# Hybrid layer with stick-breaking, matrix-memory and cross attention, and gated FFN

A Trainium2 kernel in Tile, and a series of changes to it. Each change is traced through the code, then its result is given.

The kernel normalises the memory and the reversed input, splits operands into F32R high and low parts, and forms most large products from three matmuls each in PSUM (`mm3`). Three branches follow: stick-breaking attention in `sb_attn`, a chunked matrix memory in `ml_chunk` that runs from chunk 7 to 0, and cross attention in `xa_attn`; their outputs go to `y_d` in DRAM. A gated merge, the output projection and a convolutional FFN finish the layer. SBUF tiles share slots by tag, with counts from `BUFS` or `bufs=`, and the four PSUM tags have two banks each. Semaphores are generated from the reads and writes of each tile, and a tile waits at its first write until a slot of its tag is free.

## The inputs

The reference program's inputs, by name, type and shape:

~~~text
x: float32 [1, 1024, 1024]
mem: float32 [1, 256, 1024]
g_mix: float32 [1, 1024]
w_in: float32 [1, 1024, 7176]
ml_conv_w: float32 [1, 4, 1024]
ml_conv_b: float32 [1, 1024]
ml_b_i: float32 [1, 4]
ml_b_f: float32 [1, 4]
ml_g_out: float32 [1, 4, 128]
g_mem: float32 [1, 1024]
w_mem_kv: float32 [1, 1024, 1024]
xa_g_q: float32 [1, 128]
xa_g_k: float32 [1, 128]
w_sb_out: float32 [1, 512, 1024]
w_ml_out: float32 [1, 512, 1024]
w_xa_out: float32 [1, 512, 1024]
w_o: float32 [1, 1024, 1024]
g_ffn: float32 [1, 1024]
w_up: float32 [1, 1024, 5632]
ff_conv_w: float32 [1, 3, 5632]
ff_conv_b: float32 [1, 5632]
w_down: float32 [1, 2816, 1024]
~~~

## The kernel

This version passes the check below.

~~~python
import math
from contextlib import ExitStack
import concourse.bass as bass
import concourse.tile as tile
from concourse import mybir
from concourse.masks import make_identity
from concourse._compat import with_exitstack
F32 = mybir.dt.float32
F32R = mybir.dt.float32r
AF = mybir.ActivationFunctionType
ALU = mybir.AluOpType
AX = mybir.AxisListType
PSUM = bass.MemoryType.PSUM
DRAM = bass.MemoryType.DRAM
P = 128
D = 1024
S = 1024
HALF = 512
KT = D // P
NMEM = 256
SBH, SBD = 8, 64
MLH, MLD = 4, 128
XAH, XAD = 4, 128
DFF = 2816
NF = DFF // P
NCH = S // P
EPS = 1e-6
NEG = -1.0
C_GMIX, C_GMEM, C_GFFN, C_CW, C_CB, C_GOUT, C_GQ, C_GK, C_FW, C_FB, C_BI, C_BF, C_END = (
    0, 8, 16, 24, 56, 64, 68, 69, 70, 202, 246, 247, 248)
T_SBQ, T_SBK, T_MLQ, T_MLK, T_MLO, T_XAQ, T_GATE = 0, 4, 8, 12, 16, 20, 24
@with_exitstack
def tile_hybrid_layer(ctx: ExitStack, tc: tile.TileContext, xT, memT, vecs, w_t, w_n, w_kv, w_if,
                      w_br, w_o, w_up, w_dn, outT):
    nc = tc.nc
    const = ctx.enter_context(tc.tile_pool(name="const", bufs=1))
    sb = ctx.enter_context(tc.tile_pool(name="sb", bufs=1))
    ps = ctx.enter_context(tc.tile_pool(name="ps", bufs=2, space=PSUM))
    dr = ctx.enter_context(tc.tile_pool(name="dr", bufs=1, space=DRAM))
    uid = [0]
    def nm(s):
        uid[0] += 1
        return f"{s}_{uid[0]}"
    BUFS = {"h": 16, "pg": 16, "sf": 4, "xk": 1, "xv": 1, "raw": 2, "whi": 2, "wlo": 2, "hf": 8,
            "mw": 1, "sm": 24}
    def T(shape, tag, dt=F32, bufs=None):
        return sb.tile(shape, dt, tag=tag, name=nm(tag), bufs=bufs or BUFS[tag])
    def page(tag="pg", dt=F32):
        return T([P, S], tag, dt)
    def half(dt=F32):
        return T([P, HALF], "hf", dt)
    def small(n, p=P):
        return T([p, n], "sm")
    def bank(tag):
        return ps.tile([P, HALF], F32, tag=tag, name=nm("ps_" + tag), bufs=2)
    def dtile(shape, name):
        return dr.tile(shape, F32, tag=name, name=name)
    def hs(h):
        return slice(h * HALF, (h + 1) * HALF)
    def ts(t):
        return slice(t * P, (t + 1) * P)
    ident = const.tile([P, P], F32, tag="ident", name="ident")
    make_identity(nc, ident)
    ones = const.tile([P, P], F32, tag="ones", name="ones")
    nc.vector.memset(ones, 1.0)
    nhalf = const.tile([P, 8], F32, tag="nhalf", name="nhalf")
    nc.vector.memset(nhalf, -0.5)
    vec = const.tile([P, C_END], F32, tag="vec", name="vec")
    def col(i, n=1):
        return vec[:, i:i + n]
    def split(src, hi, lo, eng=None):
        nc.scalar.activation(hi, src, AF.Copy)
        (eng or nc.vector).tensor_sub(lo, src, hi.bitcast(F32))
    def wsplit(src, tag=None):
        raw = T([P, S], "raw")
        nc.sync.dma_start(raw, src)
        hi = T([P, S], tag or "whi", F32R)
        lo = T([P, S], tag or "wlo", F32R)
        split(raw, hi, lo)
        return hi, lo
    def mm3(out, lh, ll, rh, rl, start, stop):
        nc.tensor.matmul(out, lh, rh, start=start, stop=False)
        nc.tensor.matmul(out, lh, rl, start=False, stop=False)
        nc.tensor.matmul(out, ll, rh, start=False, stop=stop)
    def rstd_cols(ps_cols, n, width):
        c = small(8)[:, :n]
        nc.vector.tensor_scalar(c, ps_cols, 1.0 / width, EPS, op0=ALU.mult, op1=ALU.add)
        r = small(8)[:, :n]
        nc.gpsimd.tensor_tensor(r, c, nhalf[:, :n], op=ALU.pow)
        return r
    def rstd_rows(acc, n):
        nt = n // P
        pc = bank("tr")
        for t in range(nt):
            nc.tensor.matmul(pc[:, t:t + 1], acc[:, ts(t)], ones[:, :1], start=True, stop=True)
        r = rstd_cols(pc[:, :nt], nt, D)
        dg = half()
        for t in range(nt):
            nc.vector.tensor_scalar(dg[:, ts(t)], ident, r[:, t:t + 1], None, op0=ALU.mult)
        pb = bank("tr")
        nc.tensor.matmul(pb[:, :n], ones, dg[:, :n], start=True, stop=True)
        return pb[:, :n]
    def norm_split(src, g, rows, hi, lo):
        n = src.shape[-1]
        t = half()[:, :n]
        nc.vector.scalar_tensor_tensor(t, src, g, rows, op0=ALU.mult, op1=ALU.mult)
        split(t, hi, lo)
    nc.sync.dma_start(vec, vecs)
    mraw = [page() for _ in range(2)]
    for i in range(2):
        nc.sync.dma_start(mraw[i].rearrange("p (k m) -> p k m", k=4),
                          memT[4 * i:4 * i + 4].rearrange("k p m -> p k m"))
    msq = [page() for _ in range(2)]
    for i in range(2):
        nc.scalar.activation(msq[i], mraw[i], AF.Square)
    nc.vector.tensor_add(msq[0], msq[0], msq[1])
    nc.vector.tensor_add(msq[0][:, :512], msq[0][:, :512], msq[0][:, 512:])
    nc.vector.tensor_add(msq[0][:, :256], msq[0][:, :256], msq[0][:, 256:512])
    mrow = rstd_rows(msq[0][:, :NMEM], NMEM)
    mh = [page(dt=F32R) for _ in range(2)]
    ml = [page(dt=F32R) for _ in range(2)]
    for k in range(KT):
        c = slice((k % 4) * NMEM, (k % 4 + 1) * NMEM)
        norm_split(mraw[k // 4][:, c], col(C_GMEM + k), mrow, mh[k // 4][:, c], ml[k // 4][:, c])
    gqk = const.tile([P, 1], F32, tag="gqk", name="gqk")
    nc.vector.tensor_mul(gqk, col(C_GQ), col(C_GK))
    xk = T([P, XAH, NMEM], "xk", bufs=1)
    xv = T([P, 2, XAH * XAD], "xv", bufs=1)
    for which in range(2):
        pm = [bank("pj") for _ in range(2)]
        for b in range(4):
            wh, wl = wsplit(w_kv[which, b])
            for m in range(2):
                for kk in range(2):
                    k = 2 * b + kk
                    c = slice((k % 4) * NMEM + m * P, (k % 4) * NMEM + (m + 1) * P)
                    mm3(pm[m], mh[k // 4][:, c], ml[k // 4][:, c], wh[:, hs(kk)], wl[:, hs(kk)],
                        k == 0, k == KT - 1)
        for m in range(2):
            if which == 1:
                nc.scalar.activation(xv[:, m, :], pm[m], AF.Copy)
                continue
            ss = small(8)
            junk = half()
            for h in range(XAH):
                nc.scalar.activation(junk[:, ts(h)], pm[m][:, ts(h)], AF.Square,
                                     accum_out=ss[:, h:h + 1])
            r = rstd_cols(ss[:, :XAH], XAH, XAD)
            kn = half()
            for h in range(XAH):
                nc.vector.tensor_scalar(kn[:, ts(h)], pm[m][:, ts(h)], r[:, h:h + 1], None, op0=ALU.mult)
            pt = bank("tr")
            for h in range(XAH):
                nc.tensor.transpose(pt[:, ts(h)], kn[:, ts(h)], ident)
            nc.vector.tensor_scalar(xk[:, :, ts(m)], pt.rearrange("p (h m) -> p h m", h=XAH),
                                    gqk, None, op0=ALU.mult)
    hh = [page("h", F32R) for _ in range(KT)]
    hl = [page("h", F32R) for _ in range(KT)]
    for h in (1, 0):
        xr = []
        for i in range(4):
            t = page()
            nc.sync.dma_start(t.rearrange("p (k r) -> p k r", k=2),
                              xT[2 * i:2 * i + 2, :, hs(h)].rearrange("k p r -> p k r"))
            xr.append(t)
        acc = page()
        nc.scalar.activation(acc, xr[0], AF.Square)
        for i in range(1, 4):
            sq = page()
            nc.scalar.activation(sq, xr[i], AF.Square)
            nc.vector.tensor_add(acc, acc, sq)
        nc.vector.tensor_add(acc[:, :HALF], acc[:, :HALF], acc[:, HALF:])
        rows = rstd_rows(acc[:, :HALF], HALF)
        for k in range(KT):
            norm_split(xr[k // 2][:, hs(k % 2)], col(C_GMIX + k), rows, hh[k][:, hs(h)], hl[k][:, hs(h)])
    def proj(src, rh, rl, consume, halves=(1, 0), tag="pj"):
        wh, wl = wsplit(src)
        for h in halves:
            p = bank(tag() if callable(tag) else tag)
            for k in range(KT):
                mm3(p, wh[:, ts(k)], wl[:, ts(k)], rh[k][:, hs(h)], rl[k][:, hs(h)], k == 0, k == KT - 1)
            consume(h, p)
    def proj_in(i, consume):
        proj(w_t[i], hh, hl, consume)
    def proj_nat(which, consume):
        ws = [wsplit(w_n[which, b], "pg") for b in range(4)]
        for t in range(NCH - 1, -1, -1):
            p = bank("pj")
            for k in range(KT):
                wh, wl = ws[k // 2]
                mm3(p, hh[k][:, ts(t)], hl[k][:, ts(t)], wh[:, hs(k % 2)], wl[:, hs(k % 2)],
                    k == 0, k == KT - 1)
            consume(t, p)
    def sb_qk(p):
        qs = [page(dt=F32R) for _ in range(2)]
        ks = [page(dt=F32R) for _ in range(2)]
        kl = page(dt=F32R)
        A, B = slice(0, 64), slice(64, 128)
        def eq(h, b):
            c = hs(h)
            nc.scalar.activation(qs[0][A, c], b[A], AF.Copy)
            nc.scalar.activation(qs[1][B, c], b[B], AF.Copy)
            nc.vector.tensor_sub(qs[0][B, c], b[A], qs[0][A, c].bitcast(F32))
            nc.vector.tensor_sub(qs[1][A, c], b[B], qs[1][B, c].bitcast(F32))
        def ek(h, b):
            c = hs(h)
            nc.scalar.activation(ks[0][A, c], b[A], AF.Copy)
            nc.scalar.activation(ks[1][B, c], b[B], AF.Copy)
            nc.scalar.activation(ks[0][B, c], b[A], AF.Copy)
            nc.scalar.activation(ks[1][A, c], b[B], AF.Copy)
            nc.vector.tensor_sub(kl[A, c], b[A], ks[0][A, c].bitcast(F32))
            nc.vector.tensor_sub(kl[B, c], b[B], ks[1][B, c].bitcast(F32))
        proj_in(T_SBQ + p, eq)
        proj_in(T_SBK + p, ek)
        return qs, ks, kl
    y_d = [dtile([4, P, S], f"y{b}_d") for b in range(3)]
    def store_y(b, j, h, src_ps):
        t = half()
        nc.scalar.activation(t, src_ps, AF.Copy)
        nc.sync.dma_start(y_d[b][j, :, hs(h)], t)
    def sb_attn(p, st):
        qs, ks, kl = st
        pv = None
        for rb in range(NCH - 1, -1, -1):
            n = (NCH - rb) * P
            nb = n // P
            if rb % 4 == 3:
                pv = bank("pv")
            sg, F = [], []
            for a in range(2):
                g, f = page("sf"), page("sf")
                for o in range(0, n, HALF):
                    w = min(HALF, n - o)
                    z = bank("z")
                    c = slice(rb * P + o, rb * P + o + w)
                    nc.tensor.matmul(z[:, :w], qs[a][:, ts(rb)], ks[a][:, c], start=True, stop=False)
                    q = slice(64 * a, 64 * a + 64)
                    nc.tensor.matmul(z[:, :w], qs[a][q, ts(rb)], kl[q, c], start=False, stop=True)
                    nc.scalar.activation(f[:, o:o + w], z[:, :w], AF.Sigmoid, scale=-0.125)
                    nc.scalar.activation(g[:, o:o + w], z[:, :w], AF.Sigmoid, scale=0.125)
                nc.gpsimd.affine_select(out=f[:, :P], in_=f[:, :P], pattern=[[1, P]], compare_op=ALU.is_gt,
                                        fill=1.0, base=0, channel_multiplier=-1)
                nc.gpsimd.affine_select(out=g[:, :P], in_=g[:, :P], pattern=[[1, P]], compare_op=ALU.is_gt,
                                        fill=0.0, base=0, channel_multiplier=-1)
                nc.vector.tensor_tensor_scan(f[:, :n], f[:, :n], f[:, :n], 1.0, op0=ALU.mult, op1=ALU.bypass)
                nc.vector.tensor_mul(g[:, 1:n], g[:, 1:n], f[:, 0:n - 1])
                sg.append(g)
            for o in range(0, nb, 4):
                m = min(4, nb - o)
                wt = []
                for a in range(2):
                    pt = bank("tr")
                    for j in range(m):
                        nc.tensor.transpose(pt[:, ts(j)], sg[a][:, ts(o + j)], ident)
                    t = half()
                    nc.scalar.activation(t[:, :m * P], pt[:, :m * P], AF.Copy)
                    wt.append(t)
                for j in range(m):
                    s = rb + o + j
                    for a in range(2):
                        nc.tensor.matmul(
                            pv[64 * a:64 * a + 64, ts(rb % 4)],
                            sbv[s // 2][:, s % 2, (2 * p + a) * 64:(2 * p + a + 1) * 64],
                            wt[a][:, ts(j)], start=(o + j == 0), stop=(o + j == nb - 1))
            if rb % 4 == 0:
                store_y(0, p, rb // 4, pv)
    st = sb_qk(0)
    sbv = [T([P, 2, HALF], "pg") for _ in range(4)]
    def ev_sbv(t, p):
        nc.scalar.activation(sbv[t // 2][:, t % 2, :], p, AF.Copy)
    proj_nat(0, ev_sbv)
    wraw = T([P, KT, 8], "hf")
    nc.sync.dma_start(wraw, w_if.rearrange("p (k n) -> p k n", n=8))
    wif = T([P, KT, P], "pg", F32R)
    nc.vector.memset(wif.bitcast(F32), 0.0)
    for g in range(2):
        src = wraw[:, :, 4 * g:4 * g + 4]
        hi = wif[:, :, 32 * g:32 * g + 4]
        nc.scalar.activation(hi, src, AF.Copy)
        nc.vector.tensor_sub(wif[:, :, 64 + 32 * g:68 + 32 * g], src, hi.bitcast(F32))
    if_d = dtile([2, MLH, S], "if_d")
    for h in (1, 0):
        p = bank("pj")
        for k in range(KT):
            nc.tensor.matmul(p[:100], wif[:, k, :100], hh[k][:, hs(h)], start=(k == 0), stop=False)
            nc.tensor.matmul(p[:100], wif[:, k, :100], hl[k][:, hs(h)], start=False, stop=(k == KT - 1))
        for g in range(2):
            a, b = half(), half()
            nc.scalar.activation(a[:MLH], p[64 + 32 * g:68 + 32 * g], AF.Copy)
            nc.vector.scalar_tensor_tensor(b[:MLH], p[32 * g:32 * g + 4], vec[:MLH, C_BI + g:C_BI + g + 1],
                                           a[:MLH], op0=ALU.add, op1=ALU.add)
            nc.sync.dma_start(if_d[g, :, hs(h)], b[:MLH])
    R = NCH * MLH
    def rows_tile():
        return T([R, P], "hf")
    gi, gf = rows_tile(), rows_tile()
    for g, t in ((0, gi), (1, gf)):
        nc.sync.dma_start(t, if_d[g].rearrange("h (c t) -> c h t", t=P))
    e = rows_tile()
    nc.scalar.activation(e, gf, AF.Abs)
    nc.scalar.activation(e, e, AF.Exp, scale=-1.0)
    u = rows_tile()
    nc.vector.tensor_scalar(u, e, 1.0, None, op0=ALU.add)
    lu = rows_tile()
    nc.scalar.activation(lu, u, AF.Ln)
    nc.vector.scalar_tensor_tensor(e, u, 1.0, e, op0=ALU.subtract, op1=ALU.subtract)
    nc.vector.reciprocal(u, u)
    nc.vector.tensor_mul(e, e, u)
    nc.vector.tensor_sub(lu, lu, e)
    bcur = rows_tile()
    nc.vector.scalar_tensor_tensor(bcur, gf, 0.0, lu, op0=ALU.min, op1=ALU.subtract)
    def suffix(cur, op):
        s = 1
        while s < P:
            nxt = rows_tile()
            nc.vector.tensor_tensor(nxt[:, :P - s], cur[:, :P - s], cur[:, s:], op=op)
            nc.vector.tensor_copy(nxt[:, P - s:], cur[:, P - s:])
            cur = nxt
            s *= 2
        return cur
    bcum = suffix(bcur, ALU.add)
    ga = T([R, P], "ga", bufs=1)
    nc.vector.tensor_sub(ga, gi, bcum)
    amax = suffix(ga, ALU.max)
    bl_d = dtile([2, R], "bl_d")
    nc.sync.dma_start(bl_d[0].rearrange("(r o) -> r o", o=1), bcum[:, 0:1])
    nc.sync.dma_start(bl_d[1].rearrange("(r o) -> r o", o=1), amax[:, 0:1])
    last = small(16, MLH)
    for g in range(2):
        nc.sync.dma_start(last[:, 8 * g:8 * g + 8].rearrange("h (c o) -> h c o", o=1),
                          bl_d[g].rearrange("(c h o) -> h c o", h=MLH, o=1))
    mp = small(8, MLH)
    nc.vector.memset(mp, 0.0)
    for c in range(NCH - 1, 0, -1):
        nc.vector.tensor_scalar(mp[:, c - 1:c], mp[:, c:c + 1], last[:, 8 + c:9 + c], last[:, c:c + 1],
                                op0=ALU.max, op1=ALU.add)
    mp_d = dtile([NCH, MLH], "mp_d")
    nc.sync.dma_start(mp_d.rearrange("c (h o) -> h c o", o=1), mp.rearrange("h (c o) -> h c o", o=1))
    mprev = small(1, R)
    nc.sync.dma_start(mprev, mp_d.rearrange("c (h o) -> (c h) o", o=1))
    gm = T([R, P], "gm", bufs=1)
    nc.vector.tensor_scalar(gm, amax, mprev, -1.0, op0=ALU.max, op1=ALU.mult)
    ge = rows_tile()
    nc.scalar.activation(ge, gm, AF.Exp, bias=mprev)
    gw = rows_tile()
    nc.scalar.activation(gw, ga, AF.Exp, bias=gm[:, 0:1])
    gfl = rows_tile()
    nc.vector.tensor_sub(gfl, gm, bcum)
    nc.scalar.activation(gfl, gfl, AF.Exp)
    me_d = dtile([2, R, P], "me_d")
    nc.sync.dma_start(me_d[0], gm)
    nc.sync.dma_start(me_d[1], ge)
    pt = bank("tr")
    for i, t in enumerate((ga, gw, gfl)):
        nc.tensor.transpose(pt[:, i * R:(i + 1) * R], t, ident[:R, :R])
    cols = const.tile([P, 3, R], F32, tag="cols", name="cols")
    nc.vector.tensor_copy(cols.rearrange("p a r -> p (a r)"), pt[:, :3 * R])
    for p in range(4):
        sb_attn(p, st)
        if p < 3:
            st = sb_qk(p + 1)
    KAP = (0.5, 0.5 / math.sqrt(MLD))
    cw = const.tile([P, 40], F32, tag="cw", name="cw")
    for g in range(2):
        for a, b, n in ((0, C_CW, 16), (32, C_CB, 4)):
            nc.vector.tensor_scalar(cw[:, a + g * n:a + (g + 1) * n], col(b + g * n, n), KAP[g], None,
                                    op0=ALU.mult)
    def conv(h, p, taps, bias, out, halo):
        n = len(taps)
        nc.scalar.activation(out, p, AF.Identity, bias=bias, scale=taps[0])
        for s in range(1, n):
            nc.vector.scalar_tensor_tensor(out[:, :HALF - s], p[:, s:], taps[s], out[:, :HALF - s],
                                           op0=ALU.mult, op1=ALU.add)
        if h == 1:
            nc.vector.tensor_copy(halo[:, :n - 1], p[:, :n - 1])
        else:
            for s in range(1, n):
                nc.vector.scalar_tensor_tensor(out[:, HALF - s:], halo[:, :s], taps[s], out[:, HALF - s:],
                                               op0=ALU.mult, op1=ALU.add)
    def ml_qk(i):
        out = page()
        g = i // 4
        halo = small(4)
        taps = [cw[:, 4 * i + 3 - s:4 * i + 4 - s] for s in range(4)]
        def ev(h, p):
            y, th = half(), half()
            conv(h, p, taps, cw[:, 32 + i:33 + i], y, halo)
            nc.scalar.activation(th, y, AF.Tanh, scale=0.5 / KAP[g])
            nc.vector.scalar_tensor_tensor(out[:, hs(h)], th, 1.0, y, op0=ALU.add, op1=ALU.mult)
        proj_in(T_MLQ + i, ev)
        return out
    def ml_o(j):
        out = page("sf")
        def ev(h, p):
            c = hs(h)
            nc.scalar.activation(out[:, c], p, AF.Tanh, scale=0.5)
            nc.vector.tensor_scalar(out[:, c], out[:, c], 1.0, 0.5, op0=ALU.add, op1=ALU.mult)
        proj_in(T_MLO + j, ev)
        return out
    def ml_chunk(g, c, q, k, o, state):
        hd = (2 * g, 2 * g + 1)
        me = T([P, 2, 2, P], "hf")
        for i in range(2):
            nc.sync.dma_start(me[:, i].rearrange("p h t -> p (h t)"),
                              me_d[i, 4 * c + 2 * g:4 * c + 2 * g + 2].rearrange("h t -> (h t)")
                              .partition_broadcast(P))
        nc.gpsimd.affine_select(out=me[:, 0], in_=me[:, 0], pattern=[[0, 2], [-1, P]], compare_op=ALU.is_ge,
                                fill=-1e30, base=0, channel_multiplier=1)
        dt_ = T([P, 2, P], "mwd", bufs=2)
        qt = T([P, 2, P], "mwq", bufs=2)
        for i, h in enumerate(hd):
            r = 4 * c + h
            nc.scalar.activation(dt_[:, i], me[:, 0, i], AF.Exp, bias=cols[:, 0, r:r + 1])
            nc.gpsimd.tensor_mul(qt[:, i], q[i][:, ts(c)], me[:, 1, i])
        pz = bank("z")
        for i in range(2):
            nc.tensor.matmul(pz[:, ts(i)], k[i][:, ts(c)], q[i][:, ts(c)], start=True, stop=True)
        nc.vector.tensor_mul(dt_.rearrange("p h t -> p (h t)"), dt_.rearrange("p h t -> p (h t)"), pz[:, :2 * P])
        vx = vext[c // 2]
        pn = bank("pv")
        first = state[0] is None
        for i, h in enumerate(hd):
            o_ = pn[:, i * 129:(i + 1) * 129]
            if not first:
                nc.tensor.matmul(o_, qt[:, i], state[0][:, i], start=True, stop=False)
            nc.tensor.matmul(o_, dt_[:, i], vx[:, c % 2, h], start=first, stop=True)
        if c > 0:
            kw = T([P, 2, P], "mwk", bufs=2)
            pk = bank("tr")
            for i, h in enumerate(hd):
                nc.tensor.transpose(pk[:, ts(i)], k[i][:, ts(c)], ident)
            for i, h in enumerate(hd):
                r = 4 * c + h
                nc.vector.tensor_scalar(kw[:, i], pk[:, ts(i)], cols[:, 1, r:r + 1], None, op0=ALU.mult)
            pst = bank("z")
            for i, h in enumerate(hd):
                nc.tensor.matmul(pst[:, i * 129:(i + 1) * 129], kw[:, i], vx[:, c % 2, h], start=True, stop=True)
            new = T([P, 2, 129], "mst", bufs=2)
            for i in range(2):
                s_ = pst[:, i * 129:(i + 1) * 129]
                if first:
                    nc.vector.tensor_copy(new[:, i], s_)
                else:
                    nc.vector.scalar_tensor_tensor(new[:, i], state[0][:, i], me[:, 1, i, 0:1], s_,
                                                   op0=ALU.mult, op1=ALU.add)
            state[0] = new
        pn2 = pn[:, :258].rearrange("p (h v) -> p h v", h=2)
        rd = small(2)
        r0 = 4 * c + 2 * g
        nc.vector.scalar_tensor_tensor(rd, pn2[:, :, 128], -1.0, cols[:, 2, r0:r0 + 2],
                                       op0=ALU.mult, op1=ALU.max)
        nc.vector.tensor_tensor(rd, rd, pn2[:, :, 128], op=ALU.max)
        nc.vector.reciprocal(rd, rd)
        ss = small(2)
        yn = T([P, 2, P], "mwy", bufs=2)
        for i in range(2):
            nc.scalar.activation(yn[:, i], pn2[:, i, :P], AF.Square, scale=rd[:, i:i + 1],
                                 accum_out=ss[:, i:i + 1])
        rr = rstd_cols(ss, 2, MLD)
        for i in range(2):
            nc.vector.tensor_scalar(yn[:, i], pn2[:, i, :P], rd[:, i:i + 1], rr[:, i:i + 1],
                                    op0=ALU.mult, op1=ALU.mult)
        py = bank("tr")
        for i in range(2):
            nc.tensor.transpose(py[:, ts(i)], yn[:, i], ident)
        for i, h in enumerate(hd):
            nc.vector.scalar_tensor_tensor(o[i][:, ts(c)], py[:, ts(i)], col(C_GOUT + h), o[i][:, ts(c)],
                                           op0=ALU.mult, op1=ALU.mult)
    def ml_group_in(g):
        q = [ml_qk(2 * g + i) for i in range(2)]
        k = [ml_qk(4 + 2 * g + i) for i in range(2)]
        return q, k
    def ml_group(g, q, k, o):
        state = [None]
        for c in range(NCH - 1, -1, -1):
            ml_chunk(g, c, q, k, o, state)
        for i in range(2):
            nc.sync.dma_start(y_d[1][2 * g + i], o[i])
    qk = ml_group_in(0)
    vext = [T([P, 2, MLH, 129], "pg") for _ in range(4)]
    for t in vext:
        nc.vector.memset(t[:, :, :, 128:129], 1.0)
    def ev_v(t, p):
        nc.scalar.activation(vext[t // 2][:, t % 2, :, :P], p.rearrange("p (h v) -> p h v", h=MLH), AF.Copy)
    proj_nat(1, ev_v)
    o0 = [ml_o(i) for i in range(2)]
    ml_group(0, *qk, o0)
    qk = ml_group_in(1)
    o1 = [ml_o(2 + i) for i in range(2)]
    def xa_q(h):
        out = page()
        pc = bank("z")
        def ev(hf, p):
            nc.scalar.activation(out[:, hs(hf)], p, AF.Copy)
            sq = half()
            nc.scalar.activation(sq, p, AF.Square)
            for t in range(4):
                nc.tensor.matmul(pc[:, 4 * hf + t:4 * hf + t + 1], sq[:, ts(t)], ones[:, :1],
                                 start=True, stop=True)
        proj_in(T_XAQ + h, ev)
        r = rstd_cols(pc[:, :8], 8, XAD)
        rs = small(8)
        nc.vector.tensor_scalar(rs, r, 1.0 / math.sqrt(XAD), None, op0=ALU.mult)
        return out, rs
    def xa_attn(h, q, rs):
        for hf in (1, 0):
            pts = [bank("tr") for _ in range(2)]
            for t2 in range(2):
                z = bank("z")
                t0 = 4 * hf + 2 * t2
                for i in range(2):
                    nc.tensor.matmul(z[:, i * NMEM:(i + 1) * NMEM], q[:, ts(t0 + i)], xk[:, h, :],
                                     start=True, stop=True)
                mx, sm = small(2), small(2)
                nc.vector.reduce_max(mx, z.rearrange("p (t m) -> p t m", t=2), axis=AX.X)
                nc.vector.scalar_tensor_tensor(mx, mx, -1.0, rs[:, t0:t0 + 2], op0=ALU.mult, op1=ALU.mult)
                pr = half()
                for i in range(2):
                    c = slice(i * NMEM, (i + 1) * NMEM)
                    nc.scalar.activation(pr[:, c], z[:, c], AF.Exp, bias=mx[:, i:i + 1],
                                         scale=rs[:, t0 + i:t0 + i + 1], accum_out=sm[:, i:i + 1])
                nc.vector.reciprocal(sm, sm)
                for i in range(2):
                    c = slice(i * NMEM, (i + 1) * NMEM)
                    nc.vector.tensor_scalar(pr[:, c], pr[:, c], sm[:, i:i + 1], None, op0=ALU.mult)
                for i in range(2):
                    for m in range(2):
                        nc.tensor.transpose(pts[m][:, ts(2 * t2 + i)],
                                            pr[:, i * NMEM + m * P:i * NMEM + (m + 1) * P], ident)
            pv = bank("pv")
            for m in range(2):
                pT = half()
                nc.scalar.activation(pT, pts[m], AF.Copy)
                nc.tensor.matmul(pv, xv[:, m, ts(h)], pT, start=(m == 0), stop=(m == 1))
            store_y(2, h, hf, pv)
    ml_group(1, *qk, o1)
    for h in range(XAH):
        xa_attn(h, *xa_q(h))
    merged = [page() for _ in range(KT)]
    for b in range(3):
        ys = [wsplit(y_d[b][j], "pg") for j in range(4)]
        for n in range(KT):
            th = {}
            def ev(h, p):
                th[h] = half()
                nc.scalar.activation(th[h], p, AF.Tanh, scale=0.5)
            proj_in(T_GATE + 8 * b + n, ev)
            if n % 2 == 0:
                wh, wl = wsplit(w_br[b, n // 2])
            for h in (1, 0):
                p = bank("pj")
                for j in range(4):
                    c = slice(((n % 2) * 4 + j) * P, ((n % 2) * 4 + j + 1) * P)
                    mm3(p, wh[:, c], wl[:, c], ys[j][0][:, hs(h)], ys[j][1][:, hs(h)], j == 0, j == 3)
                dst = merged[n][:, hs(h)]
                if b == 0:
                    nc.vector.scalar_tensor_tensor(dst, th[h], 1.0, p, op0=ALU.add, op1=ALU.mult)
                else:
                    nc.vector.scalar_tensor_tensor(th[h], th[h], 1.0, p, op0=ALU.add, op1=ALU.mult)
                    nc.vector.tensor_add(dst, dst, th[h])
    m_hi = [page("h", F32R) for _ in range(KT)]
    m_lo = [page("h", F32R) for _ in range(KT)]
    for h in (1, 0):
        for n in range(KT):
            split(merged[n][:, hs(h)], m_hi[n][:, hs(h)], m_lo[n][:, hs(h)])
    x1_d = dtile([KT, P, S], "x1_d")
    h2h = [page(dt=F32R) for _ in range(KT)]
    h2l = [page(dt=F32R) for _ in range(KT)]
    for h in (1, 0):
        x1p, x1s = [], []
        acc = half()
        def ev(d):
            def f(h, p):
                xr = half()
                nc.sync.dma_start(xr, xT[d, :, hs(h)])
                if d % 2 == 0:
                    x1p.append(page("sf"))
                x1 = x1p[d // 2][:, hs(d % 2)]
                nc.vector.scalar_tensor_tensor(x1, p, 0.5, xr, op0=ALU.mult, op1=ALU.add)
                nc.sync.dma_start(x1_d[d, :, hs(h)], x1)
                x1s.append(x1)
                if d == 0:
                    nc.scalar.activation(acc, x1, AF.Square)
                else:
                    nc.scalar.activation(xr, x1, AF.Square)
                    nc.vector.tensor_add(acc, acc, xr)
            return f
        for d in range(KT):
            proj(w_o[d], m_hi, m_lo, ev(d), halves=(h,))
        rows = rstd_rows(acc, HALF)
        for k in range(KT):
            norm_split(x1s[k], col(C_GFFN + k), rows, h2h[k][:, hs(h)], h2l[k][:, hs(h)])
    cyc = [0]
    def any_bank():
        cyc[0] += 1
        return ("pj", "z", "tr", "pv")[cyc[0] % 4]
    def ffn_up(f):
        ys = {}
        act = page("h" if f < 16 else ("sf" if f < 20 else ("xk" if f < 21 else "xv")))
        for g in range(2):
            i = g * NF + f
            halo = small(4)
            taps = [col(C_FW + 3 * i + 2 - s) for s in range(3)]
            def ev(h, p):
                y = half()
                conv(h, p, taps, col(C_FB + i), y, halo)
                if g == 0:
                    ys[h] = y
                else:
                    nc.scalar.activation(y, y, AF.Silu)
                    nc.vector.tensor_mul(act[:, hs(h)], y, ys[h])
            proj(w_up[i], h2h, h2l, ev, tag=any_bank)
        return act
    acts = [ffn_up(f) for f in range(NF)]
    for dh in range(2):
        pb = [bank(t) for _ in range(2) for t in ("pj", "z", "tr", "pv")]
        for f2 in range(NF // 2):
            wh, wl = wsplit(w_dn[dh, f2])
            for ff in range(2):
                f = 2 * f2 + ff
                ah, al = page(dt=F32R), page(dt=F32R)
                split(acts[f], ah, al)
                for d in range(4):
                    c = slice(ff * HALF + d * P, ff * HALF + (d + 1) * P)
                    for h in range(2):
                        mm3(pb[2 * d + h], wh[:, c], wl[:, c], ah[:, hs(h)], al[:, hs(h)], f == 0, f == NF - 1)
        for d in range(4):
            for h in range(2):
                dd = 4 * dh + d
                t = half()
                nc.sync.dma_start(t, x1_d[dd, :, hs(h)])
                nc.vector.tensor_add(t, t, pb[2 * d + h])
                nc.sync.dma_start(outT[dd, :, hs(h)], t)
def _lay_out(inp):
    import numpy as np
    f = {k: np.asarray(v) for k, v in inp.items()}
    def tiles(w):
        n = w.shape[1] // P
        return w.reshape(KT, P, n, P).transpose(2, 1, 0, 3).reshape(n, P, KT * P)
    def wide(w):
        return w.reshape(4, 2, P, HALF).transpose(0, 2, 1, 3).reshape(4, P, 2 * HALF)
    def cols(v):
        return v.reshape(-1, P).T
    a = {}
    a["xT"] = f["x"][0][::-1].T.reshape(KT, P, S)
    a["memT"] = f["mem"][0].T.reshape(KT, P, NMEM)
    w = f["w_in"][0]
    o = [0]
    for n in (512, 512, 512, 512, 512, 512, 512, 4, 4, 512, 3072):
        o.append(o[-1] + n)
    sbq, sbk, sbv, mlq, mlk, mlv, mlo, mli, mlf, xaq, gate = (w[:, o[i]:o[i + 1]] for i in range(11))
    a["w_t"] = np.concatenate([tiles(t) for t in (sbq, sbk, mlq, mlk, mlo, xaq, gate)])
    a["w_n"] = np.stack([wide(sbv), wide(mlv)])
    kv = f["w_mem_kv"][0]
    a["w_kv"] = np.stack([wide(kv[:, :512]), wide(kv[:, 512:])])
    a["w_if"] = np.concatenate([mli, mlf], axis=1).reshape(KT, P, 8).transpose(1, 0, 2).reshape(P, KT * 8)
    a["w_br"] = np.stack([
        f[n][0].reshape(4, P, 4, 2, P).transpose(2, 1, 3, 0, 4).reshape(4, P, S)
        for n in ("w_sb_out", "w_ml_out", "w_xa_out")])
    a["w_o"] = tiles(f["w_o"][0])
    a["w_up"] = tiles(f["w_up"][0])
    a["w_dn"] = f["w_down"][0].reshape(NF // 2, 2, P, 2, HALF).transpose(3, 0, 2, 1, 4).reshape(2, NF // 2, P, S)
    z = np.zeros((P, C_END), np.float32)
    z[:, C_GMIX:C_GMIX + 8] = cols(f["g_mix"][0])
    z[:, C_GMEM:C_GMEM + 8] = cols(f["g_mem"][0])
    z[:, C_GFFN:C_GFFN + 8] = cols(f["g_ffn"][0])
    z[:, C_CW:C_CW + 32] = f["ml_conv_w"][0].T.reshape(8, P, 4).transpose(1, 0, 2).reshape(P, 32)
    z[:, C_CB:C_CB + 8] = cols(f["ml_conv_b"][0])
    z[:, C_GOUT:C_GOUT + 4] = f["ml_g_out"][0].T
    z[:, C_GQ] = f["xa_g_q"][0]
    z[:, C_GK] = f["xa_g_k"][0]
    z[:, C_FW:C_FW + 132] = f["ff_conv_w"][0].T.reshape(44, P, 3).transpose(1, 0, 2).reshape(P, 132)
    z[:, C_FB:C_FB + 44] = cols(f["ff_conv_b"][0])
    z[:MLH, C_BI] = f["ml_b_i"][0]
    z[:MLH, C_BF] = f["ml_b_f"][0]
    a["vecs"] = z
    return {k: np.ascontiguousarray(v) for k, v in a.items()}
_ARGS = ("xT", "memT", "vecs", "w_t", "w_n", "w_kv", "w_if", "w_br", "w_o", "w_up", "w_dn")
def kernel(**inputs):
    import numpy as np
    import concourse.bacc as bacc
    from concourse.bass_utils import run_bass_kernel_spmd
    nc = bacc.Bacc("TRN2", target_bir_lowering=False, num_devices=1)
    laid = _lay_out(inputs)
    arrays, args = {}, []
    for name in _ARGS:
        v = laid[name]
        arrays[f"in_{name}_dram"] = v
        args.append(nc.dram_tensor(f"in_{name}_dram", v.shape, mybir.dt.from_np(v.dtype), kind="ExternalInput").ap())
    args.append(nc.dram_tensor("out_0_dram", (KT, P, S), F32, kind="ExternalOutput").ap())
    with tile.TileContext(nc) as tc:
        tile_hybrid_layer(tc, *args)
    r = run_bass_kernel_spmd(nc, [arrays], core_ids=[0])
    o = r.results[0]["out_0_dram"].reshape(D, S)
    return np.ascontiguousarray(o.T[::-1])[None]
~~~

## The check

Each version is built for the chip and then run in the instruction-level simulator with its race detector on. The run must end, and the outputs must be finite and agree with the reference within bounds. A version can fail by a data race (a PSUM bank conflict among them), a semaphore race, a deadlock, NaN or inf, wrong values, a read of memory that it has not written, or a refusal by the build. The simulator fills memory that was never written with NaN and refuses most reads of bytes that still belong to an earlier tile. Tile gives a tile its slot at its first write; tiles of one tag take their slots in the order in which the code first writes them, while other ready work may be reordered; a deadlock over slots is found when the kernel is built.

## Change 1, to the kernel above

~~~diff
--- before.py
+++ after.py
@@ -292,7 +292,7 @@
             nc.sync.dma_start(if_d[g, :, hs(h)], b[:MLH])
     R = NCH * MLH
     def rows_tile():
-        return T([R, P], "hf")
+        return T([R, P], "mw")
     gi, gf = rows_tile(), rows_tile()
     for g, t in ((0, gi), (1, gf)):
         nc.sync.dma_start(t, if_d[g].rearrange("h (c t) -> c h t", t=P))
@@ -406,8 +406,8 @@
                               .partition_broadcast(P))
         nc.gpsimd.affine_select(out=me[:, 0], in_=me[:, 0], pattern=[[0, 2], [-1, P]], compare_op=ALU.is_ge,
                                 fill=-1e30, base=0, channel_multiplier=1)
-        dt_ = T([P, 2, P], "mwd", bufs=2)
-        qt = T([P, 2, P], "mwq", bufs=2)
+        dt_ = T([P, 2, P], "mw")
+        qt = T([P, 2, P], "mw")
         for i, h in enumerate(hd):
             r = 4 * c + h
             nc.scalar.activation(dt_[:, i], me[:, 0, i], AF.Exp, bias=cols[:, 0, r:r + 1])
@@ -425,7 +425,7 @@
                 nc.tensor.matmul(o_, qt[:, i], state[0][:, i], start=True, stop=False)
             nc.tensor.matmul(o_, dt_[:, i], vx[:, c % 2, h], start=first, stop=True)
         if c > 0:
-            kw = T([P, 2, P], "mwk", bufs=2)
+            kw = T([P, 2, P], "mw")
             pk = bank("tr")
             for i, h in enumerate(hd):
                 nc.tensor.transpose(pk[:, ts(i)], k[i][:, ts(c)], ident)
@@ -452,7 +452,7 @@
         nc.vector.tensor_tensor(rd, rd, pn2[:, :, 128], op=ALU.max)
         nc.vector.reciprocal(rd, rd)
         ss = small(2)
-        yn = T([P, 2, P], "mwy", bufs=2)
+        yn = T([P, 2, P], "mw")
         for i in range(2):
             nc.scalar.activation(yn[:, i], pn2[:, i, :P], AF.Square, scale=rd[:, i:i + 1],
                                  accum_out=ss[:, i:i + 1])
@@ -489,7 +489,7 @@
     o1 = [ml_o(2 + i) for i in range(2)]
     def xa_q(h):
         out = page()
-        pc = bank("z")
+        pc = bank("pv")
         def ev(hf, p):
             nc.scalar.activation(out[:, hs(hf)], p, AF.Copy)
             sq = half()
@@ -536,28 +536,49 @@
     ml_group(1, *qk, o1)
     for h in range(XAH):
         xa_attn(h, *xa_q(h))
+    NG = 12
+    gate_d = dtile([NG, P, S], "gate_d")
+    def gate(i, store):
+        th = {}
+        def ev(h, p):
+            th[h] = half()
+            nc.scalar.activation(th[h], p, AF.Tanh, scale=0.5)
+            if store:
+                nc.sync.dma_start(gate_d[i, :, hs(h)], th[h])
+        proj_in(T_GATE + i, ev)
+        return th
+    for i in range(NG):
+        gate(i, True)
     merged = [page() for _ in range(KT)]
-    for b in range(3):
-        ys = [wsplit(y_d[b][j], "pg") for j in range(4)]
-        for n in range(KT):
-            th = {}
-            def ev(h, p):
-                th[h] = half()
-                nc.scalar.activation(th[h], p, AF.Tanh, scale=0.5)
-            proj_in(T_GATE + 8 * b + n, ev)
-            if n % 2 == 0:
-                wh, wl = wsplit(w_br[b, n // 2])
-            for h in (1, 0):
-                p = bank("pj")
-                for j in range(4):
-                    c = slice(((n % 2) * 4 + j) * P, ((n % 2) * 4 + j + 1) * P)
-                    mm3(p, wh[:, c], wl[:, c], ys[j][0][:, hs(h)], ys[j][1][:, hs(h)], j == 0, j == 3)
-                dst = merged[n][:, hs(h)]
-                if b == 0:
-                    nc.vector.scalar_tensor_tensor(dst, th[h], 1.0, p, op0=ALU.add, op1=ALU.mult)
-                else:
-                    nc.vector.scalar_tensor_tensor(th[h], th[h], 1.0, p, op0=ALU.add, op1=ALU.mult)
-                    nc.vector.tensor_add(dst, dst, th[h])
+    def get_gate(i):
+        if i >= NG:
+            return gate(i, False)
+        th = {}
+        for h in (1, 0):
+            th[h] = half()
+            nc.sync.dma_start(th[h], gate_d[i, :, hs(h)])
+        return th
+    ths = {0: get_gate(0)}
+    for i in range(3 * KT):
+        b, n = i // KT, i % KT
+        if i + 1 < 3 * KT:
+            ths[i + 1] = get_gate(i + 1)
+        if n == 0:
+            ys = [wsplit(y_d[b][j], "pg") for j in range(4)]
+        if n % 2 == 0:
+            wh, wl = wsplit(w_br[b, n // 2])
+        th = ths.pop(i)
+        for h in (1, 0):
+            p = bank("pj")
+            for j in range(4):
+                c = slice(((n % 2) * 4 + j) * P, ((n % 2) * 4 + j + 1) * P)
+                mm3(p, wh[:, c], wl[:, c], ys[j][0][:, hs(h)], ys[j][1][:, hs(h)], j == 0, j == 3)
+            dst = merged[n][:, hs(h)]
+            if b == 0:
+                nc.vector.scalar_tensor_tensor(dst, th[h], 1.0, p, op0=ALU.add, op1=ALU.mult)
+            else:
+                nc.vector.scalar_tensor_tensor(th[h], th[h], 1.0, p, op0=ALU.add, op1=ALU.mult)
+                nc.vector.tensor_add(dst, dst, th[h])
     m_hi = [page("h", F32R) for _ in range(KT)]
     m_lo = [page("h", F32R) for _ in range(KT)]
     for h in (1, 0):
~~~

The change moves `rows_tile`, `dt_`, `qt`, `kw` and `yn` to tag `mw`, puts `pc` in bank `pv`, and reads twelve gates back from `gate_d` with a one-step prefetch. Two things are to be checked: whether the slots that `BUFS` gives `mw` cover all its tiles alive at once, and whether the `hf` slots cover the gates in `ths` beside the other halves.

`BUFS` gives `mw` one slot. `gi` and `gf` are loaded from `if_d` in that order, so `gi` takes it. The last reader of `gi` is `nc.vector.tensor_sub(ga, gi, bcum)`; `bcum` is `suffix(bcur, ALU.add)`, and `bcur` is computed from `gf`. The circle closes: the load of `gf` waits for the slot of `gi`, that slot waits for the `tensor_sub`, the `tensor_sub` waits for `bcum`, and `bcum` waits for `gf`. Two tiles must live together in one slot.

`dt_` and `qt` would close a second circle: from the second chunk on, `dt_` holds the slot until its matmul into `pn`, which follows the matmul of `qt` in the same group. `ml_chunk` reads `me_d` and `cols`, both made from the row tiles, so the first circle is met first.

`ths` holds gates `i` and `i + 1`, two halves each: 4 of the 8 `hf` slots, and the merge loop makes no other halves. That place holds, but the load of `gf` never starts.

Verdict: it deadlocks.

Result: the version deadlocked.

~~~text
DeadlockException: Deadlock detected!
Tile ps_z_228_1113 (needed by I-1114, InstMatmult from kernel.py::236) is waiting for a slot of tag 'z' of pool 'ps' (bufs=2); all of that tag's slots are held by ps_z_218_1073, ps_z_225_1100.
Tile sf_216_1071 (needed by I-1077, InstActivation from kernel.py::240) is waiting for a slot of tag 'sf' of pool 'sb' (bufs=4); all of that tag's slots are held by sf_203_1022, sf_206_1035, sf_213_1058, sf_217_1072.
Tile mw_174_924 (needed by I-926, InstDMACopy from kernel.py::298) is waiting for a slot of tag 'mw' of pool 'sb' (bufs=1); all of that tag's slots are held by mw_173_923.
[cut]
~~~

## Change 2, to the kernel above

~~~diff
--- before.py
+++ after.py
@@ -452,7 +452,7 @@
         nc.vector.tensor_tensor(rd, rd, pn2[:, :, 128], op=ALU.max)
         nc.vector.reciprocal(rd, rd)
         ss = small(2)
-        yn = T([P, 2, P], "mwy", bufs=2)
+        yn = T([P, 2, P], "mw")
         for i in range(2):
             nc.scalar.activation(yn[:, i], pn2[:, i, :P], AF.Square, scale=rd[:, i:i + 1],
                                  accum_out=ss[:, i:i + 1])
~~~

The change moves `yn` in `ml_chunk` from tag `mwy` with two buffers to tag `mw`, whose count comes from `BUFS`. Two things are to be checked: whether the transposes into `py` can finish with one `yn` before the next chunk's first write needs its slot, and whether no other tile alive at that time holds a slot of `mw`.

`yn` is first written by the `AF.Square` activation, rewritten by `tensor_scalar` with `rr`, and last read by `nc.tensor.transpose(py[:, ts(i)], yn[:, i], ident)`. Those transposes need `rd`, `rr` and a bank of `tr`, which has two. Ahead of `py` in that tag stand this chunk's `pk`, freed once `kw` is written, and the previous chunk's `py`, freed by the write of `o[i]`. Nothing in that chain reads a tile of the next chunk, so the next `AF.Square` waits for the transposes and then receives the slot. One buffer costs overlap only.

`BUFS` has `"mw": 1`, and `yn` is the only tile with that tag: `rows_tile` takes `hf`, the other SBUF tiles made in the chunk take `hf`, `sm`, `mwd`, `mwq`, `mwk` and `mst`, and `ga` and `gm` have their own tags. One `yn` per chunk therefore meets one slot, 16 times over two groups. A `[P, 2, P]` tile is 1 KiB per partition, so the pool shrinks from two such slots to one.

Verdict: it passes the check.

Result: the version passed the check.

## Change 3, on top of change 2

~~~diff
--- before.py
+++ after.py
@@ -42,7 +42,7 @@
         uid[0] += 1
         return f"{s}_{uid[0]}"
     BUFS = {"h": 16, "pg": 16, "sf": 4, "xk": 1, "xv": 1, "raw": 2, "whi": 2, "wlo": 2, "hf": 8,
-            "mw": 1, "sm": 24}
+            "mw": 8, "sm": 24}
     def T(shape, tag, dt=F32, bufs=None):
         return sb.tile(shape, dt, tag=tag, name=nm(tag), bufs=bufs or BUFS[tag])
     def page(tag="pg", dt=F32):
@@ -292,7 +292,7 @@
             nc.sync.dma_start(if_d[g, :, hs(h)], b[:MLH])
     R = NCH * MLH
     def rows_tile():
-        return T([R, P], "hf")
+        return T([R, P], "mw")
     gi, gf = rows_tile(), rows_tile()
     for g, t in ((0, gi), (1, gf)):
         nc.sync.dma_start(t, if_d[g].rearrange("h (c t) -> c h t", t=P))
@@ -406,8 +406,8 @@
                               .partition_broadcast(P))
         nc.gpsimd.affine_select(out=me[:, 0], in_=me[:, 0], pattern=[[0, 2], [-1, P]], compare_op=ALU.is_ge,
                                 fill=-1e30, base=0, channel_multiplier=1)
-        dt_ = T([P, 2, P], "mwd", bufs=2)
-        qt = T([P, 2, P], "mwq", bufs=2)
+        dt_ = T([P, 2, P], "mw")
+        qt = T([P, 2, P], "mw")
         for i, h in enumerate(hd):
             r = 4 * c + h
             nc.scalar.activation(dt_[:, i], me[:, 0, i], AF.Exp, bias=cols[:, 0, r:r + 1])
@@ -425,7 +425,7 @@
                 nc.tensor.matmul(o_, qt[:, i], state[0][:, i], start=True, stop=False)
             nc.tensor.matmul(o_, dt_[:, i], vx[:, c % 2, h], start=first, stop=True)
         if c > 0:
-            kw = T([P, 2, P], "mwk", bufs=2)
+            kw = T([P, 2, P], "mw")
             pk = bank("tr")
             for i, h in enumerate(hd):
                 nc.tensor.transpose(pk[:, ts(i)], k[i][:, ts(c)], ident)
@@ -489,7 +489,7 @@
     o1 = [ml_o(2 + i) for i in range(2)]
     def xa_q(h):
         out = page()
-        pc = bank("z")
+        pc = bank("pv")
         def ev(hf, p):
             nc.scalar.activation(out[:, hs(hf)], p, AF.Copy)
             sq = half()
@@ -536,28 +536,49 @@
     ml_group(1, *qk, o1)
     for h in range(XAH):
         xa_attn(h, *xa_q(h))
+    NG = 12
+    gate_d = dtile([NG, P, S], "gate_d")
+    def gate(i, store):
+        th = {}
+        def ev(h, p):
+            th[h] = half()
+            nc.scalar.activation(th[h], p, AF.Tanh, scale=0.5)
+            if store:
+                nc.sync.dma_start(gate_d[i, :, hs(h)], th[h])
+        proj_in(T_GATE + i, ev)
+        return th
+    for i in range(NG):
+        gate(i, True)
     merged = [page() for _ in range(KT)]
-    for b in range(3):
-        ys = [wsplit(y_d[b][j], "pg") for j in range(4)]
-        for n in range(KT):
-            th = {}
-            def ev(h, p):
-                th[h] = half()
-                nc.scalar.activation(th[h], p, AF.Tanh, scale=0.5)
-            proj_in(T_GATE + 8 * b + n, ev)
-            if n % 2 == 0:
-                wh, wl = wsplit(w_br[b, n // 2])
-            for h in (1, 0):
-                p = bank("pj")
-                for j in range(4):
-                    c = slice(((n % 2) * 4 + j) * P, ((n % 2) * 4 + j + 1) * P)
-                    mm3(p, wh[:, c], wl[:, c], ys[j][0][:, hs(h)], ys[j][1][:, hs(h)], j == 0, j == 3)
-                dst = merged[n][:, hs(h)]
-                if b == 0:
-                    nc.vector.scalar_tensor_tensor(dst, th[h], 1.0, p, op0=ALU.add, op1=ALU.mult)
-                else:
-                    nc.vector.scalar_tensor_tensor(th[h], th[h], 1.0, p, op0=ALU.add, op1=ALU.mult)
-                    nc.vector.tensor_add(dst, dst, th[h])
+    def get_gate(i):
+        if i >= NG:
+            return gate(i, False)
+        th = {}
+        for h in (1, 0):
+            th[h] = half()
+            nc.sync.dma_start(th[h], gate_d[i, :, hs(h)])
+        return th
+    ths = {0: get_gate(0)}
+    for i in range(3 * KT):
+        b, n = i // KT, i % KT
+        if i + 1 < 3 * KT:
+            ths[i + 1] = get_gate(i + 1)
+        if n == 0:
+            ys = [wsplit(y_d[b][j], "pg") for j in range(4)]
+        if n % 2 == 0:
+            wh, wl = wsplit(w_br[b, n // 2])
+        th = ths.pop(i)
+        for h in (1, 0):
+            p = bank("pj")
+            for j in range(4):
+                c = slice(((n % 2) * 4 + j) * P, ((n % 2) * 4 + j + 1) * P)
+                mm3(p, wh[:, c], wl[:, c], ys[j][0][:, hs(h)], ys[j][1][:, hs(h)], j == 0, j == 3)
+            dst = merged[n][:, hs(h)]
+            if b == 0:
+                nc.vector.scalar_tensor_tensor(dst, th[h], 1.0, p, op0=ALU.add, op1=ALU.mult)
+            else:
+                nc.vector.scalar_tensor_tensor(th[h], th[h], 1.0, p, op0=ALU.add, op1=ALU.mult)
+                nc.vector.tensor_add(dst, dst, th[h])
     m_hi = [page("h", F32R) for _ in range(KT)]
     m_lo = [page("h", F32R) for _ in range(KT)]
     for h in (1, 0):
~~~

The change gives `mw` eight slots, moves `rows_tile`, `dt_`, `qt` and `kw` to it, puts `pc` in bank `pv`, and prefetches gates, twelve of them through `gate_d`. Two things are to be checked: whether eight `mw` slots cover the row tiles alive together through both `suffix` calls, and whether the `hf` slots cover the gates held in `ths` beside other halves.

`gi`, `gf`, `e`, `u`, `lu` and `bcur` are the first row tiles: 6 of 8 slots. The write of `bcur` is the last read of `gf` and `lu`, and `e` and `u` end before it, so the first `suffix` needs `gi`, `cur` and `nxt`. `gi` ends at the write of `ga`, which has its own tag; the second `suffix` needs `bcum`, `cur` and `nxt`. `bcum`, `ge`, `gw` and `gfl` at the end make 4. In `ml_chunk`, `dt_`, `qt`, `kw` and `yn` are last used inside their chunk, so eight slots hold two chunks. Eight slots of 1 KiB equal what the four `mw*` tags took in the kernel printed at the top.

At step `i`, `ths` holds gates `i` and `i + 1`, two halves each: 4 of 8 `hf` slots. Gate `i - 1` was consumed one step earlier. In the `NG` loop each half is freed by its store to `gate_d`, and the reloads depend on those stores. `pc` is read by `rstd_cols` before `xa_attn` writes `pv`, and that tag has two banks.

Verdict: it passes the check.

Result: the version passed the check.

## Change 4, to the kernel above

~~~diff
--- before.py
+++ after.py
@@ -596,7 +596,7 @@
         return ("pj", "z", "tr", "pv")[cyc[0] % 4]
     def ffn_up(f):
         ys = {}
-        act = page("h" if f < 16 else ("sf" if f < 20 else ("xk" if f < 21 else "xv")))
+        act = page("h" if f < 16 else ("sf" if f < 20 else "pg"))
         for g in range(2):
             i = g * NF + f
             halo = small(4)
~~~

The change takes the last two `act` pages in `ffn_up` from tag `pg` instead of `xk` and `xv`. Two things are to be checked: whether `pg` has a free slot at the first write of each of these pages while `h2h` and `h2l` are still to be read, and whether `pg` keeps enough slots for `ah` and `al` while those pages stay alive.

`h2h` and `h2l` hold 8 pages each, all 16 slots of `pg`, and every `proj(w_up[i], h2h, h2l, ...)` reads them up to `f` = 21. The page for `f` = 20 is first written by `nc.vector.tensor_mul(act[:, hs(h)], y, ys[h])`, which must wait. While it waits, four `hf` tiles stay alive: two in `ys` and two `y`. The projections for `f` = 21 read none of these; they need weights and PSUM banks, and `conv` frees the banks by writing four more `hf` tiles. Four and four are exactly the 8 slots of `hf`, so all of `f` = 21 proceeds. Its last matmuls release the 16 pages, and both `act` pages then get slots.

In the final loop those two pages live until the second `dh` ends, leaving 14 slots. Each `f` takes one `ah` and one `al`, both last read by that step's own matmuls into `pb`, so 14 slots hold seven pairs. `pb` takes all eight banks, but `conv` has by then read the earlier ones.

Verdict: it passes the check.

Result: the version passed the check.
